# A change to a kernel

A Trainium2 kernel in raw Bass. Each change is traced through the code before it is run; then its result is given, and at the end why.

## The inputs

From the reference program:

~~~python
D_MODEL = 1024
BATCH = 1
SEQ = 512
DEPTH = 1
DIFF_HEADS = 4
DIFF_QK_DIM = 64
DIFF_V_DIM = 2 * DIFF_QK_DIM
DIFF_WIDTH = DIFF_HEADS * DIFF_V_DIM
MOBA_HEADS = 8
MOBA_HEAD_DIM = 64
MOBA_WIDTH = MOBA_HEADS * MOBA_HEAD_DIM
MOBA_BLOCK = 256
MOBA_TOPK = 3
MOBA_Q_CHUNK = 16
MIX_WIDTH = DIFF_WIDTH + MOBA_WIDTH
IN_WIDTH = 4 * DIFF_WIDTH + 4 * MOBA_WIDTH
N_BUCKETS = 32
MAX_DISTANCE = 128
N_BIAS_HEADS = DIFF_HEADS + MOBA_HEADS
Q_BLOCK = 128
NORM_EPS = 1e-6
SUBLN_EPS = 1e-5
NEG = -1e30
kernel_name = "hymba_diff_moba_hybrid"
_drawn_inputs = setup_inputs
def setup_inputs(seed: int = 0) -> dict:
    key = jax.random.key(seed)
    ks = jax.random.split(key, 8)
    x = jax.random.normal(ks[0], (BATCH, SEQ, D_MODEL), jnp.float32)
    norm_pre_g = 1.0 + 0.02 * jax.random.normal(ks[1], (DEPTH, D_MODEL), jnp.float32)
    w_in = jax.random.normal(ks[2], (DEPTH, D_MODEL, IN_WIDTH), jnp.float32) * D_MODEL ** -0.5
    diff_lambda = 0.1 * jax.random.normal(ks[3], (DEPTH, 4, DIFF_QK_DIM), jnp.float32)
    diff_subln_g = 1.0 + 0.02 * jax.random.normal(ks[4], (DEPTH, DIFF_V_DIM), jnp.float32)
    w_out = jax.random.normal(ks[5], (DEPTH, MIX_WIDTH, D_MODEL), jnp.float32) * MIX_WIDTH ** -0.5
    norm_post_g = 1.0 + 0.02 * jax.random.normal(ks[6], (DEPTH, D_MODEL), jnp.float32)
    rel_bias = 0.2 * jax.random.normal(ks[7], (N_BUCKETS, N_BIAS_HEADS), jnp.float32)
    return {"x": x, "norm_pre_g": norm_pre_g, "w_in": w_in, "diff_lambda": diff_lambda,
            "diff_subln_g": diff_subln_g, "w_out": w_out, "norm_post_g": norm_post_g,
            "rel_bias": rel_bias}
def setup_inputs(seed=0):
    import zlib
    import numpy as np
    out = dict(_drawn_inputs(seed))
    spreads = {}
    factors = {'diff_lambda': 8.0, 'diff_subln_g': 4.119, 'norm_post_g': 3.88}
    for name, (base, spread) in spreads.items():
        noise = np.random.default_rng([zlib.crc32(name.encode()), seed]).standard_normal(out[name].shape)
        drawn = base * np.exp(spread * noise) if base else spread * noise
        out[name] = __import__('jax').numpy.asarray(drawn.astype(out[name].dtype))
    for name, factor in factors.items():
        out[name] = (out[name] * factor).astype(out[name].dtype)
    return out
~~~

## The kernel

This version passes the check below. Parts that the changes do not touch are left out, as marked.

~~~python
import math
from contextlib import ExitStack
import concourse.bass as bass
from concourse import mybir
def bass_hymba_diff_moba_layer(
    nc: bass.Bass,
    x: bass.AP,
    norm_pre_g: bass.AP,
    w_in: bass.AP,
    diff_lambda: bass.AP,
    diff_subln_g: bass.AP,
    w_out: bass.AP,
    norm_post_g: bass.AP,
    rel_bias: bass.AP,
    out: bass.AP,
):
    fp32 = mybir.dt.float32
    fp16 = mybir.dt.float16
    ALU = mybir.AluOpType
    ACT = mybir.ActivationFunctionType
    P = 128
    SEQ, DM = x.shape[1], x.shape[2]
    TILES = SEQ // P
    KT = DM // P
    WIDTH = SEQ
    DH = 64
    CHUNKS = WIDTH // P
    DIFF_HEADS = 4
    HEADS = rel_bias.shape[1]
    BUCKETS = rel_bias.shape[0]
    MAX_DISTANCE = 128
    NORM_EPS, SUBLN_EPS = 1e-6, 1e-5
    LAMBDA_INIT = 0.8 - 0.6 * math.exp(-0.3 * 0)
    MASKED = -3e38
    W_SCALE = 64.0
    Q_SCALE = DH ** -0.5 / W_SCALE
    U_SCALE = 1.0 / W_SCALE
    ROOT_MEAN = DM ** -0.5
    GATE_SCALE = 2.0 * W_SCALE
    D = WIDTH
    GROUPS = [("v", 0, 2 * D), ("q", 0, 0), ("k", 0, D), ("v", 1, 6 * D), ("q", 1, 4 * D), ("k", 1, 5 * D),
              ("g", 1, 7 * D), ("g", 0, 3 * D)]
    IN_UNITS = len(GROUPS) * TILES
    Y_UNITS = 2 * TILES
    UNITS = IN_UNITS + Y_UNITS
    QUARTERS = 4 * (len(GROUPS) + 2)
    DOWN = list(range(TILES - 1, -1, -1))
    def unit_of(u):
        if u >= IN_UNITS:
            y = u - IN_UNITS
            return "y", y % 2, DOWN[y // 2], len(GROUPS) + y % 2
        kind, region, _ = GROUPS[u // TILES]
        i = u % TILES
        return kind, region, DOWN[i] if kind == "g" else i, u // TILES
    UNIT = {unit_of(u)[:3]: u for u in range(UNITS)}
    STEPS = [(r, t, c) for r in range(2) for t in DOWN for c in range(CHUNKS)]
    NSTEP = len(STEPS)
    SLOTS = NSTEP + 2
    HALF = NSTEP // 2
    FIRST_UNITS = 3 * TILES
    shares = [(2, 1)] * HALF + [(2, 2)] * (HALF // 2) + [(1, 1)] * (HALF // 2) + [(2, 2), (0, 2)]
    quarters = iter((u, q) for u in range(FIRST_UNITS, UNITS) for q in range(4))
    FILL = [tuple([next(quarters) for _ in range(n)] for n in share) for share in shares]
    FILL_END = [[u for part in FILL[j] for u, q in part if q == 3] for j in range(SLOTS)]
    WARM_UP = (8, 2, 8)
    XRES_SLOT = NSTEP - 7
    FILL_LAST = list(quarters)
    LAST_UNITS = [u for u, q in FILL_LAST if q == 3]
    SPLIT_AHEAD = 4
    SPLIT_AT_UNIT = [[u + SPLIT_AHEAD] if u < 2 * TILES else [2 * u - SPLIT_AHEAD, 2 * u - SPLIT_AHEAD + 1]
                     for u in range(FIRST_UNITS)]
    SPLIT_SLOTS = [j for j in range(6 * TILES) if j not in (4, 6, 10, 14)]
    SPLIT_IN_SLOT = [[5 * TILES + n for n, slot in enumerate(SPLIT_SLOTS) if slot == j] for j in range(SLOTS)]
    AT_HALF = {HALF + 4 * (i + 1) + 2 + half: (DOWN[i], half) for i in range(TILES - 1) for half in range(2)}
    AT_ORDER = [(t, half) for t in DOWN for half in range(2)]
    def at_bank(t, half):
        return ((2 * TILES - 1 - t) + (half if t == 0 else 0)) % 2
    TWICE_SLOT = {4 * m - 3: m for m in range(1, 2 * TILES)}
    K_UNITS = [u for u in range(IN_UNITS) if unit_of(u)[0] == "k"]
    POST_SLOT = {STEPS[i][:2]: i + 2 for i in range(NSTEP) if i % 4 == 3}
    PT_ORDER_X = [("x", 0, 0), ("x", 0, 1), ("x", 2, 0)]
    SCORE_USES_X = 2
    PT_ORDER = list(PT_ORDER_X)
# ... lines 84 to 86 left out
    PT_USE = {k: n for n, k in enumerate(PT_ORDER)}
    X_USES = len(PT_ORDER_X)
    X_PARTS = [2] + [1] * (TILES - 1)
    def x_count(t, part=0):
        return sum(X_PARTS[:t]) + part + 1
    def pt_use(*key):
        return PT_USE[key] - X_USES
# ... lines 94 to 97 left out
    ROW = SEQ + P
    bias_rows = nc.dram_tensor("bias_rows", (HEADS, ROW), fp32, kind="Internal")
    strip_view = bass.AP(tensor=bias_rows, offset=0, ap=[[1, P], [ROW, HEADS], [1, SEQ]])
    def first_distance(b):
        exact = BUCKETS // 2
        if b <= exact:
            return b
        return next(n for n in range(exact, SEQ + 1)
                    if n == SEQ or min(exact + int(math.log(n / exact) / math.log(MAX_DISTANCE / exact)
                                                   * (BUCKETS - exact)), BUCKETS - 1) >= b)
    ctx = ExitStack()
    with ctx:
        def sb(name, shape, dt=fp32):
            return ctx.enter_context(nc.sbuf_tensor(name, shape, dt))
        def sem(name):
            return ctx.enter_context(nc.semaphore(name))
# ... lines 114 to 119 left out
        y_sb = area[:, 2 * DM:4 * DM].rearrange("p (b d) -> p b d", b=2)
        stage = sb("stage", [P, 4, 2 * WIDTH])
        w_hi = sb("w_hi", [P, 3, KT, WIDTH], fp16)
        w_lo = sb("w_lo", [P, 3, KT, WIDTH], fp16)
        q_hi = sb("q_hi", [P, 2 * CHUNKS, SEQ], fp16)
        q_lo = sb("q_lo", [P, 2 * CHUNKS, SEQ], fp16)
        at_hi = q_hi[:, 0:CHUNKS, :].rearrange("p c (e s) -> p (c e) s", s=P).rearrange("p (b e) s -> p b e s", b=2)
        at_lo = q_lo[:, 0:CHUNKS, :].rearrange("p c (e s) -> p (c e) s", s=P).rearrange("p (b e) s -> p b e s", b=2)
# ... lines 128 to 134 left out
        g_row = sb("g_row", [P, DM])
        g_rows = g_row[0:KT, 0:P]
        g_cols = sb("g_cols", [P, KT])
# ... lines 138 to 152 left out
        minus_half = sb("minus_half", [P, 4])
        x_sq = sb("x_sq", [P, TILES])
        x_half_sq = sb("x_half_sq", [P, 1])
        x_ms = sb("x_ms", [P, TILES])
        x_rstd = sb("x_rstd", [P, TILES])
        sub_sq = sb("sub_sq", [P, TILES, DIFF_HEADS])
        sub_ms = sb("sub_ms", [P, TILES, DIFF_HEADS])
        sub_rstd = sb("sub_rstd", [P, TILES, DIFF_HEADS])
        y_sq = sb("y_sq", [P, TILES, 2])
        y_part = sb("y_part", [P, TILES])
        y_ms = sb("y_ms", [P, TILES])
        y_rstd = sb("y_rstd", [P, TILES])
        bias_area = q_twice[0:HEADS, :, :, :, :].rearrange("p b m c s -> p (b m c s)").bitcast(fp32)
        row_sb = bias_area[:, 0:ROW]
        rel_t = bias_area[:, ROW:ROW + BUCKETS]
        unit_ps = ctx.enter_context(nc.psum_tensor("unit_ps", [P, 2, 512], fp32))
        score_ps = ctx.enter_context(nc.psum_tensor("score_ps", [P, 2, 512], fp32))
        pt_ps = ctx.enter_context(nc.psum_tensor("pt_ps", [P, 2, 512], fp32))
        o_ps = ctx.enter_context(nc.psum_tensor("o_ps", [P, 2, 512], fp32))
        xt_banks = [pt_ps, score_ps]
        def x_part(t, part):
            n = KT // X_PARTS[t]
            banks = xt_banks[t % 2][:, part:part + 2 // X_PARTS[t], :]
            return (ht[:, :, part * n:(part + 1) * n, t * P:(t + 1) * P],
                    banks.rearrange("p b (k s) -> p (b k) s", s=P))
# ... lines 178 to 180 left out
        g_scaled = sem("g_scaled")
        gpost_loaded = sem("gpost_loaded")
        small_loaded = sem("small_loaded")
        rel_loaded = sem("rel_loaded")
        rows_stored = sem("rows_stored")
        strips_loaded = sem("strips_loaded")
        w_loaded = [sem(f"w_loaded{i}") for i in range(4)]
        xres_loaded = sem("xres_loaded")
        stored = [sem(f"stored{i}") for i in range(2)]
        stored_last = sem("stored_last")
        split_hi = sem("split_hi")
        split_lo = sem("split_lo")
        consts_ready = sem("consts_ready")
        ident_zero = sem("ident_zero")
        x_squared = sem("x_squared")
        x_half_squared = sem("x_half_squared")
        x_mean = sem("x_mean")
        x_rstd_ready = sem("x_rstd_ready")
        xs_ready = sem("xs_ready")
        ht_hi_ready = sem("ht_hi_ready")
        ht_ready = sem("ht_ready")
        unit_done = sem("unit_done")
        unit_read = sem("unit_read")
        unit_freed = sem("unit_freed")
        q_doubled = sem("q_doubled")
        k_paired = sem("k_paired")
        row_built = sem("row_built")
        row_masked = sem("row_masked")
        lam_dots = sem("lam_dots")
        lam_exps = sem("lam_exps")
        lam_ready = sem("lam_ready")
        score_ready = sem("score_ready")
        logits_ready = sem("logits_ready")
# ... lines 214 to 231 left out
        at_ready = sem("at_ready")
        y_weighted = sem("y_weighted")
        y_squared = sem("y_squared")
        y_part_ready = sem("y_part_ready")
        y_mean = sem("y_mean")
        y_rstd_ready = sem("y_rstd_ready")
# ... lines 238 to 241 left out
        def _(sp):
            def load_quarter(n):
                if n >= 4:
                    sp.wait_ge(split_lo, n - 3)
                g, k = n // 4, 2 * (n % 4)
                if g < len(GROUPS):
                    col = GROUPS[g][2]
                    src = w_in_v[:, k:k + 2, col:col + WIDTH]
                else:
                    col = (g - len(GROUPS)) * WIDTH
                    src = w_out_v[:, k:k + 2, col:col + WIDTH]
                sp.dma_start(stage[:, n % 4, :].rearrange("p (k n) -> p k n", k=2), src)\
                    .then_inc(w_loaded[n % 4], 16)
            def double_queries(m):
                r, t, _ = STEPS[4 * m]
                if m:
                    sp.wait_ge(q_doubled, 64 * m)
                if m >= 2:
                    sp.wait_ge(score_ready, SCORE_USES_X + 4 * (m - 1))
                sp.wait_ge(unit_freed, UNIT["q", r, CHUNKS - 1] + 1)
                for head in range(2):
                    src = q_hi[head * DH:(head + 1) * DH, r * CHUNKS:(r + 1) * CHUNKS, t * P:(t + 1) * P]
                    for half in range(2):
                        sp.dma_start(q_twice[half * DH:(half + 1) * DH, m % 2, head, :, :], src)\
                            .then_inc(q_doubled, 16)
            def pair_keys(u):
                _, r, c, _ = unit_of(u)
                sp.wait_ge(unit_freed, u + 1)
                if K_UNITS.index(u):
                    sp.wait_ge(k_paired, 64 * K_UNITS.index(u))
                for head in range(2):
                    for part in range(2):
                        half = (head + part) % 2
                        sp.dma_start(k_pair[half * DH:(half + 1) * DH, head, r * CHUNKS + c, :],
                                     k_natural[head * DH:(head + 1) * DH, u % 2, part, :]).then_inc(k_paired, 16)
            def load_x(t):
                sp.dma_start(x_sb[:, t, :], x_v[t]).then_inc(x_loaded[t], 16)
# ... lines 279 to 298 left out
            sp.wait_ge(g_turned, 1)
            sp.dma_start(g_row[:, :], norm_post_g[0].partition_broadcast(P)).then_inc(gpost_loaded, 16)
            for u in range(1, FIRST_UNITS):
                for n in SPLIT_AT_UNIT[u]:
# ... lines 303 to 307 left out
            for j in range(SLOTS):
# ... lines 309 to 316 left out
                if j == XRES_SLOT:
                    sp.wait_ge(split_lo, QUARTERS)
                    sp.dma_start(stage[:, :, :], x[0].rearrange("(t p) d -> p t d", p=P))\
                        .then_inc(xres_loaded, 16)
            for i, t in enumerate(DOWN[:-1]):
                sp.wait_ge(y_ready, i + 1)
                sp.dma_start(out_v[t], y_sb[:, t % 2, :]).then_inc(stored[t % 2], 16)
            for half in range(2):
                cols = slice(half * WIDTH, (half + 1) * WIDTH)
                sp.wait_ge(y_ready, TILES + half)
                sp.dma_start(out_v[0][:, cols], y_sb[:, 0, cols]).then_inc(stored_last, 16)
            sp.wait_ge(stored[0], 16)
            sp.wait_ge(stored[1], 16 * 2)
            sp.wait_ge(stored_last, 16 * 2)
        @block.gpsimd
        def _(pool):
            nc.gpsimd.memset(ident[:, :], 0.0).then_inc(ident_zero, 1)
            nc.gpsimd.memset(minus_half[:, :], -0.5).then_inc(consts_ready, 1)
            pool.wait_ge(ident_zero, 1)
            nc.gpsimd.affine_select(out=ident[:, :], in_=ident[:, :], compare_op=ALU.not_equal, fill=1.0,
                                    base=0, pattern=[[-1, P]], channel_multiplier=1).then_inc(consts_ready, 1)
            pool.wait_ge(consts_ready, 2)
            for t in range(TILES):
                pool.wait_ge(x_squared, t + 1)
                if t == 0:
                    pool.wait_ge(x_half_squared, 1)
                    nc.gpsimd.tensor_tensor(x_ms[:, 0:1], x_sq[:, 0:1], x_half_sq[:, :], ALU.add)\
                        .then_inc(x_mean, 1)
                else:
                    nc.gpsimd.tensor_scalar(x_ms[:, t:t + 1], x_sq[:, t:t + 1], NORM_EPS, 1.0,
                                            ALU.add, ALU.mult).then_inc(x_mean, 1)
                pool.wait_ge(x_mean, t + 1)
                nc.gpsimd.tensor_tensor(x_rstd[:, t:t + 1], x_ms[:, t:t + 1], minus_half[:, 0:1],
                                        ALU.pow).then_inc(x_rstd_ready, 1)
            nc.gpsimd.memset(row_sb[:, 0:P - 1], MASKED).then_inc(row_masked, 1)
            pool.wait_ge(rel_loaded, 16)
            for b in range(BUCKETS):
                lo = first_distance(b)
                hi = first_distance(b + 1) if b + 1 < BUCKETS else SEQ + 1
                last = nc.gpsimd.tensor_copy(row_sb[:, P - 1 + lo:P - 1 + hi],
                                             rel_t[:, b:b + 1].to_broadcast([HEADS, hi - lo]))
                if b == BUCKETS - 1:
                    last.then_inc(row_built, 1)
            pool.wait_ge(small_loaded, 32)
            keep = (1.0 - LAMBDA_INIT) ** 2
            for i, t in enumerate(DOWN):
                pool.wait_ge(sub_squared, DIFF_HEADS * (i + 1))
                nc.gpsimd.tensor_scalar(sub_ms[:, t, :], sub_sq[:, t, :], 1.0 / (2 * DH * keep),
                                        SUBLN_EPS / keep, ALU.mult, ALU.add).then_inc(sub_mean, 1)
                pool.wait_ge(sub_mean, i + 1)
                nc.gpsimd.tensor_tensor(sub_rstd[:, t, :], sub_ms[:, t, :], minus_half[:, :],
                                        ALU.pow).then_inc(sub_rstd_ready, 1)
                pool.wait_ge(sub_rstd_ready, i + 1)
                rows = gates[:, 0, t, :].rearrange("p (h d) -> p h d", h=DIFF_HEADS)
                nc.gpsimd.tensor_tensor(rows, rows, sub_rstd[:, t, :].unsqueeze(2).to_broadcast([P, DIFF_HEADS, P]),
                                        ALU.mult).then_inc(sub_scaled, 1)
                pool.wait_ge(sub_scaled, i + 1)
                nc.gpsimd.tensor_tensor(rows, rows, subln[:, :].unsqueeze(1).to_broadcast([P, DIFF_HEADS, P]),
                                        ALU.mult).then_inc(diff_normed, 1)
            for i, t in enumerate(DOWN):
                pool.wait_ge(y_squared, 2 * i + 1)
                nc.gpsimd.tensor_scalar(y_part[:, t:t + 1], y_sq[:, t, 0:1], NORM_EPS * W_SCALE ** 2, 1.0,
                                        ALU.add, ALU.mult).then_inc(y_part_ready, 1)
                pool.wait_ge(y_part_ready, i + 1)
                pool.wait_ge(y_squared, 2 * (i + 1))
                nc.gpsimd.tensor_tensor(y_ms[:, t:t + 1], y_sq[:, t, 1:2], y_part[:, t:t + 1],
                                        ALU.add).then_inc(y_mean, 1)
                pool.wait_ge(y_mean, i + 1)
                nc.gpsimd.tensor_tensor(y_rstd[:, t:t + 1], y_ms[:, t:t + 1], minus_half[:, 0:1],
                                        ALU.pow).then_inc(y_rstd_ready, 1)
        @block.tensor
        def _(pe):
            def x_transposes(t, part=0):
                pe.wait_ge(xs_ready, x_count(t, part))
                if t >= 2:
                    pe.wait_ge(ht_ready, x_count(t - 2, X_PARTS[t - 2] - 1))
                n = KT // X_PARTS[t]
                for k in range(part * n, (part + 1) * n):
                    last = nc.tensor.transpose(xt_banks[t % 2][:, k // 4, (k % 4) * P:(k % 4 + 1) * P],
                                               x_sb[:, t, k * P:(k + 1) * P], ident[:, :])
                last.then_inc(pt_ready if t % 2 == 0 else score_ready, 1)
            def warm_up(n):
                for _ in range(n):
                    nc.tensor.matmul(unit_ps[:, 1, 0:P], ident[:, :], ident[:, :], start=True, stop=True)
            def unit_quarter(u, q):
                kind, half, i, g = unit_of(u)
                bank = unit_ps[:, u % 2, :]
                if q == 0:
                    if u >= IN_UNITS + 2:
                        pe.wait_ge(y_weighted, u - 1 - IN_UNITS)
                    elif u >= 2:
                        pe.wait_ge(unit_freed, u - 1)
                    if kind == "y":
                        pe.wait_ge(at_ready, 2 * (TILES - i))
                    else:
                        pe.wait_ge(ht_ready, x_count(i if kind in "vg" else TILES - 1))
                if (u, q) == (0, 2):
                    pe.wait_ge(ht_ready, 2)
                pe.wait_ge(split_lo, 4 * g + q + 1)
                for k in (2 * q, 2 * q + 1):
                    wh, wl = w_hi[:, g % 3, k, :], w_lo[:, g % 3, k, :]
                    if kind in "qk":
                        cols = slice(i * P, (i + 1) * P)
                        terms = [(wh[:, cols], ht[:, 0, k, :]), (wh[:, cols], ht[:, 1, k, :]),
                                 (wl[:, cols], ht[:, 0, k, :])]
                    elif kind == "y":
                        ah, al = at_hi[:, i % 2, k, :], at_lo[:, i % 2, k, :]
                        terms = [(ah, wh), (ah, wl), (al, wh)]
                    else:
                        rows = slice(i * P, (i + 1) * P)
                        hh, hl = ht[:, 0, k, rows], ht[:, 1, k, rows]
                        terms = [(hh, wh), (hh, wl), (hl, wh)]
                    for n, (a, b) in enumerate(terms):
                        last = nc.tensor.matmul(bank, a, b, start=(k == 0 and n == 0),
                                                stop=(k == KT - 1 and n == 2))
                if q == 3:
                    last.then_inc(unit_done, 1)
            def scores(i):
                r, t, c = STEPS[i]
                ch, n = r * CHUNKS + c, (t + 1) * P
                pe.wait_ge(q_doubled, 64 * (i // 4 + 1))
                pe.wait_ge(unit_freed, UNIT["q", r, c] + 1)
                pe.wait_ge(k_paired, 64 * (K_UNITS.index(UNIT["k", r, c]) + 1))
                if i >= 1:
                    pe.wait_ge(logits_ready, 2 * i)
                rows = slice(t * P, (t + 1) * P)
                for m in range(2):
                    nc.tensor.matmul(score_ps[:, m, 0:n], q_twice[:, (i // 4) % 2, m, c, :],
                                     k_pair[:, m, ch, 0:n], start=True, stop=False)
                for m in range(2):
                    part = slice(m * DH, (m + 1) * DH)
                    last = nc.tensor.matmul(score_ps[:, m, 0:n], q_lo[part, ch, rows],
                                            k_pair[part, m, ch, 0:n], start=False, stop=True)
                last.then_inc(score_ready, 1)
            def p_transposes(i):
                r, t, c = STEPS[i]
                if r == 0:
                    pe.wait_ge(combined, i + 1)
                else:
                    pe.wait_ge(exp_done, 2 * (i + 1))
                if pt_use("p", i):
                    pe.wait_ge(pt_freed, pt_use("p", i))
                for m in range(1 + r):
                    for k in range(t + 1):
                        cols = slice(k * P, (k + 1) * P)
                        last = nc.tensor.transpose(pt_ps[:, m, cols], probs[:, i % 2, m, cols], ident[:, :])
                last.then_inc(pt_ready, 1)
            def values(i):
                r, t, c = STEPS[i]
                o = i // 4
                if i % 4 == 0 and o >= 2:
                    pe.wait_ge(o_freed, o - 1)
                pe.wait_ge(unit_freed, UNIT["v", r, t] + 1)
                pe.wait_ge(pt_freed, pt_use("p", i) + 1)
                width = 2 * DH // (1 + r)
                for m in range(1 + r):
                    col = c * P + m * width
                    src = slice(r * WIDTH + col, r * WIDTH + col + width)
                    for k in range(t + 1):
                        ks = slice(k * P, (k + 1) * P)
                        ph, pl = pt_hi[:, i % 2, m, ks], pt_lo[:, i % 2, m, ks]
                        for n, (a, b) in enumerate(((ph, v_hi), (ph, v_lo), (pl, v_hi))):
                            last = nc.tensor.matmul(o_ps[:, o % 2, col:col + width], a, b[:, k, src],
                                                    start=(k == 0 and n == 0), stop=(k == t and n == 2))
                last.then_inc(values_done, 1)
            def a_transposes(t, half):
                pe.wait_ge(gated, TILES - t)
                pe.wait_ge(diff_gated, TILES - t)
                n = AT_ORDER.index((t, half))
                if half and t:
                    pe.wait_ge(at_ready, n)
                for e in range(CHUNKS):
                    cols = slice(e * P, (e + 1) * P)
                    last = nc.tensor.transpose(o_ps[:, at_bank(t, half), cols], gates[:, half, t, cols],
                                               ident[:, :])
                last.then_inc(at_turned, 1)
            pe.wait_ge(consts_ready, 2)
            warm_up(WARM_UP[0])
            pe.wait_ge(gpre_loaded, 16)
            nc.tensor.transpose(unit_ps[:, 0, 0:KT], g_rows[:, :], ident[0:KT, 0:KT]).then_inc(g_turned, 1)
            warm_up(WARM_UP[1])
            for part in range(X_PARTS[0]):
# ... lines 499 to 514 left out
                if j >= 2:
                    values(j - 2)
                if 1 <= j <= NSTEP:
                    p_transposes(j - 1)
                for u, q in FILL[j][1]:
                    unit_quarter(u, q)
            for half in range(2):
                a_transposes(0, half)
            for u, q in FILL_LAST:
                unit_quarter(u, q)
        @block.scalar
        def _(act):
            last_square = []
            def square(dst, src, done, count, scale=ROOT_MEAN):
                if last_square:
                    act.wait_ge(*last_square.pop())
                n = src.shape[-1]
                nc.scalar.activation(junk[:, 0:n], src, ACT.Square, scale=scale, accum_out=dst).then_inc(done, 1)
                last_square.append((done, count))
            def split(n):
                g, k = n // 4, 2 * (n % 4)
                act.wait_ge(w_loaded[n % 4], 16 * (n // 4 + 1))
                if g >= 3:
                    act.wait_ge(unit_done, 4 * (g - 2))
                src = stage[:, n % 4, :].rearrange("p (k n) -> p k n", k=2)
                if g < len(GROUPS):
                    if n == 0:
                        act.wait_ge(g_scaled, 1)
                    nc.scalar.activation(w_hi[:, g % 3, k, :], src[:, 0, :], ACT.Copy, scale=g_cols[:, k:k + 1])
                    nc.scalar.activation(w_hi[:, g % 3, k + 1, :], src[:, 1, :], ACT.Copy,
                                         scale=g_cols[:, k + 1:k + 2]).then_inc(split_hi, 1)
                else:
                    nc.scalar.activation(w_hi[:, g % 3, k:k + 2, :], src, ACT.Copy,
                                         scale=W_SCALE).then_inc(split_hi, 1)
            def unit(u):
                kind, r, i, g = unit_of(u)
                act.wait_ge(unit_done, u + 1)
                if kind == "y":
                    square(y_sq[:, i, r:r + 1], unit_ps[:, u % 2, :], y_squared, u - IN_UNITS + 1)
                    return
                src = unit_ps[:, u % 2, :]
                if kind == "g":
                    act.wait_ge(unit_freed, u - 1)
                    act.wait_ge(logits_ready, NSTEP)
                    if r == 0 and TILES - 1 - i >= 2:
                        act.wait_ge(diff_gated, TILES - 2 - i)
                    ins = nc.scalar.activation(tanh_sb[:, u % 2, :], src, ACT.Tanh, scale=0.5 * U_SCALE)
                elif kind == "v":
                    ins = nc.scalar.activation(v_hi[:, i, r * WIDTH:(r + 1) * WIDTH], src, ACT.Copy,
                                               scale=U_SCALE)
                elif kind == "q":
                    ins = nc.scalar.activation(q_hi[:, r * CHUNKS + i, :], src, ACT.Copy, scale=Q_SCALE)
                else:
                    if K_UNITS.index(u) >= 2:
                        act.wait_ge(k_paired, 64 * (K_UNITS.index(u) - 1))
                    ins = nc.scalar.activation(k_natural[:, u % 2, 0, :], src, ACT.Copy, scale=U_SCALE)
                ins.then_inc(unit_read, 1)
            def x_hi(t, part=0):
                if t % 2 == 0:
                    act.wait_ge(pt_ready, PT_USE["x", t, part] + 1)
                else:
                    act.wait_ge(score_ready, t // 2 + 1)
                dst, src = x_part(t, part)
                nc.scalar.activation(dst[:, 0], src, ACT.Copy).then_inc(ht_hi_ready, 1)
            def exps(i):
                r, t, c = STEPS[i]
                n = (t + 1) * P
                if i >= 2:
                    act.wait_ge(pt_ready, PT_USE["p", i - 2] + 1)
                for m in range(2):
                    act.wait_ge(logits_ready, 2 * i + m + 1)
                    nc.scalar.activation(probs[:, i % 2, m, 0:n], neglog[:, i % 2, m, 0:n], ACT.Exp,
                                         bias=negmax[:, i, m:m + 1], scale=-1.0,
                                         accum_out=sums[:, i, m:m + 1]).then_inc(exp_done, 1)
            def p_hi(i):
                r, t, c = STEPS[i]
                n = (t + 1) * P
                if i >= 2:
                    act.wait_ge(values_done, i - 1)
                act.wait_ge(pt_ready, PT_USE["p", i] + 1)
                nc.scalar.activation(pt_hi[:, i % 2, 0:1 + r, 0:n], pt_ps[:, 0:1 + r, 0:n],
                                     ACT.Copy).then_inc(pt_read, 1)
            def a_hi(t, half):
                n = AT_ORDER.index((t, half))
                act.wait_ge(at_turned, n + 1)
                if t < 2:
                    act.wait_ge(unit_done, UNIT["y", 1, t + 2] + 1)
                nc.scalar.activation(at_hi[:, t % 2, half * CHUNKS:(half + 1) * CHUNKS, :],
                                     o_ps[:, at_bank(t, half), :].rearrange("p (e s) -> p e s", s=P),
                                     ACT.Copy, scale=1.0 / GATE_SCALE).then_inc(at_read, 1)
            def x_square(t):
                act.wait_ge(x_loaded[t], 16)
                square(x_sq[:, t:t + 1], x_sb[:, t, 0:DM // X_PARTS[t]], x_squared, t + 1)
            x_square(0)
            split(0)
            x_hi(0, 0)
            x_hi(0, 1)
            split(1)
            x_square(1)
            split(2)
            split(3)
            x_square(2)
            x_hi(1)
            x_square(3)
            for u in range(FIRST_UNITS):
                if u + 2 < TILES:
                    x_hi(u + 2)
                for n in SPLIT_AT_UNIT[u]:
                    split(n)
                unit(u)
                if u == 2:
                    act.wait_ge(lam_dots, 2)
                    nc.scalar.activation(lam_exp[:, :], lam_dot[:, :], ACT.Exp).then_inc(lam_exps, 1)
            for j in range(SLOTS):
# ... lines 629 to 638 left out
                for (r, t), s in POST_SLOT.items():
                    if s == j - 1 and r == 0:
                        act.wait_ge(o_freed, TILES - t)
                        for h in range(DIFF_HEADS):
                            square(sub_sq[:, t, h:h + 1], gates[:, 0, t, h * P:(h + 1) * P], sub_squared,
                                   DIFF_HEADS * (TILES - 1 - t) + h + 1, scale=1.0)
            for half in range(2):
                a_hi(0, half)
            for u in LAST_UNITS:
                unit(u)
        @block.vector
        def _(dve):
            def split(n):
                g, k = n // 4, 2 * (n % 4)
                dve.wait_ge(split_hi, n + 1)
                src = stage[:, n % 4, :].rearrange("p (k n) -> p k n", k=2)
                if g < len(GROUPS):
                    nc.vector.scalar_tensor_tensor(w_lo[:, g % 3, k, :], src[:, 0, :], g_cols[:, k:k + 1],
                                                   w_hi[:, g % 3, k, :], ALU.mult, ALU.subtract)
                    nc.vector.scalar_tensor_tensor(w_lo[:, g % 3, k + 1, :], src[:, 1, :],
                                                   g_cols[:, k + 1:k + 2], w_hi[:, g % 3, k + 1, :], ALU.mult,
                                                   ALU.subtract).then_inc(split_lo, 1)
                else:
                    nc.vector.scalar_tensor_tensor(w_lo[:, g % 3, k:k + 2, :], src, W_SCALE,
                                                   w_hi[:, g % 3, k:k + 2, :], ALU.mult,
                                                   ALU.subtract).then_inc(split_lo, 1)
            def unit(u):
                kind, r, i, g = unit_of(u)
                src = unit_ps[:, u % 2, :]
                if kind == "y":
                    dve.wait_ge(y_squared, u - IN_UNITS + 1)
                    if u == IN_UNITS:
                        dve.wait_ge(gpost_loaded, 16)
                    if i < 2:
                        dve.wait_ge(stored[i % 2], 16)
                    cols = slice(r * WIDTH, (r + 1) * WIDTH)
                    nc.vector.tensor_tensor(y_sb[:, i % 2, cols], src, g_row[:, cols], ALU.mult)\
                        .then_inc(y_weighted, 1)
                    return
                dve.wait_ge(unit_read, u + 1)
                if kind == "g" and r == 0:
                    nc.vector.scalar_tensor_tensor(tanh_sb[:, u % 2, :], tanh_sb[:, u % 2, :], 1.0, src,
                                                   ALU.add, ALU.mult).then_inc(unit_freed, 1)
                    dve.wait_ge(unit_freed, u + 1)
                    dve.wait_ge(diff_normed, TILES - i)
                    nc.vector.tensor_tensor(gates[:, 0, i, :], gates[:, 0, i, :], tanh_sb[:, u % 2, :],
                                            ALU.mult).then_inc(diff_gated, 1)
                    return
                if kind == "g":
                    dve.wait_ge(k_paired, 64 * len(K_UNITS))
                    ins = nc.vector.scalar_tensor_tensor(gates[:, r, i, :], tanh_sb[:, u % 2, :], 1.0, src,
                                                         ALU.add, ALU.mult)
                else:
                    if kind == "v":
                        hi, lo = (a[:, i, r * WIDTH:(r + 1) * WIDTH] for a in (v_hi, v_lo))
                    elif kind == "q":
                        hi, lo = (a[:, r * CHUNKS + i, :] for a in (q_hi, q_lo))
                    else:
                        hi, lo = k_natural[:, u % 2, 0, :], k_natural[:, u % 2, 1, :]
                    ins = nc.vector.scalar_tensor_tensor(lo, src, Q_SCALE if kind == "q" else U_SCALE, hi,
                                                         ALU.mult, ALU.subtract)
                ins.then_inc(unit_freed, 1)
            def x_norm(t, part=0):
                dve.wait_ge(x_rstd_ready, t + 1)
                n = DM // X_PARTS[t]
                cols = slice(part * n, (part + 1) * n)
                nc.vector.tensor_scalar(x_sb[:, t, cols], x_sb[:, t, cols], x_rstd[:, t:t + 1], 1.0,
                                        ALU.mult, ALU.mult).then_inc(xs_ready, 1)
            def x_lo(t, part=0):
                dve.wait_ge(ht_hi_ready, x_count(t, part))
                dst, src = x_part(t, part)
                nc.vector.tensor_tensor(dst[:, 1], src, dst[:, 0], ALU.subtract).then_inc(ht_ready, 1)
            def logits(i):
                r, t, c = STEPS[i]
                n = (t + 1) * P
                if i >= 2:
                    dve.wait_ge(exp_done, 2 * (i - 1))
                dve.wait_ge(score_ready, SCORE_USES_X + i + 1)
                for m in range(2):
                    h = c if r == 0 else DIFF_HEADS + 2 * c + m
                    nc.vector.tensor_tensor_reduce(out=neglog[:, i % 2, m, 0:n], in0=score_ps[:, m, 0:n],
                                                   in1=strips[:, h, 0:n][:, ::-1], scale=-1.0, scalar=-MASKED,
                                                   op0=ALU.add, op1=ALU.min,
                                                   accum_out=negmax[:, i, m:m + 1]).then_inc(logits_ready, 1)
            def normalizers(i):
                r, t, c = STEPS[i]
                n = (t + 1) * P
                dve.wait_ge(exp_done, 2 * (i + 1))
                nc.vector.reciprocal(rsums[:, i, :], sums[:, i, :]).then_inc(rsum_ready, 1)
                if r == 0:
                    dve.wait_ge(rsum_ready, i + 1)
                    if i == 0:
                        dve.wait_ge(lam_ready, 1)
                    nc.vector.scalar_tensor_tensor(ratio[:, i:i + 1], rsums[:, i, 1:2], neglam[:, :],
                                                   sums[:, i, 0:1], ALU.mult, ALU.mult).then_inc(ratio_ready, 1)
                    dve.wait_ge(ratio_ready, i + 1)
                    p0, p1 = probs[:, i % 2, 0, 0:n], probs[:, i % 2, 1, 0:n]
                    nc.vector.scalar_tensor_tensor(p0, p1, ratio[:, i:i + 1], p0, ALU.mult,
                                                   ALU.add).then_inc(combined, 1)
            def p_lo(i):
                r, t, c = STEPS[i]
                n = (t + 1) * P
                dve.wait_ge(pt_read, pt_use("p", i) + 1)
                nc.vector.tensor_tensor(pt_lo[:, i % 2, 0:1 + r, 0:n], pt_ps[:, 0:1 + r, 0:n],
                                        pt_hi[:, i % 2, 0:1 + r, 0:n], ALU.subtract).then_inc(pt_freed, 1)
            def a_lo(t, half):
                dve.wait_ge(at_read, AT_ORDER.index((t, half)) + 1)
                chunks = slice(half * CHUNKS, (half + 1) * CHUNKS)
                nc.vector.scalar_tensor_tensor(
                    at_lo[:, t % 2, chunks, :].rearrange("p e s -> p (e s)"), o_ps[:, at_bank(t, half), :],
                    1.0 / GATE_SCALE, at_hi[:, t % 2, chunks, :].rearrange("p e s -> p (e s)"), ALU.mult,
                    ALU.subtract).then_inc(at_ready, 1)
            def head_rows(r, t, dst):
                i0 = r * HALF + 4 * (TILES - 1 - t)
                o = i0 // 4
                dve.wait_ge(values_done, i0 + 4)
                dve.wait_ge(rsum_ready, i0 + 4)
                heads = DIFF_HEADS * (1 + r)
                f = rsums[:, i0:i0 + 4, 0] if r == 0 else rsums[:, i0:i0 + 4, :].rearrange("p i m -> p (i m)")
                nc.vector.tensor_tensor(dst.rearrange("p (h d) -> p h d", h=heads),
                                        o_ps[:, o % 2, :].rearrange("p (h d) -> p h d", h=heads),
                                        f.unsqueeze(2).to_broadcast([P, heads, WIDTH // heads]),
                                        ALU.mult).then_inc(o_freed, 1)
            def gate_moba(t):
                i = TILES - 1 - t
                if i:
                    dve.wait_ge(gated, i)
                head_rows(1, t, heads_out[:, :])
                dve.wait_ge(o_freed, TILES + i + 1)
                nc.vector.tensor_tensor(gates[:, 1, t, :], heads_out[:, :], gates[:, 1, t, :],
                                        ALU.mult).then_inc(gated, 1)
            def finish_rows(t):
                i = TILES - 1 - t
                parts = 1 if t else 2
                dve.wait_ge(y_weighted, 2 * (i + 1))
                dve.wait_ge(y_rstd_ready, i + 1)
                if i == 0:
                    dve.wait_ge(xres_loaded, 16)
                for part in range(parts):
                    cols = slice(part * DM // parts, (part + 1) * DM // parts)
                    nc.vector.scalar_tensor_tensor(y_sb[:, t % 2, cols], y_sb[:, t % 2, cols],
                                                   y_rstd[:, t:t + 1], stage[:, t, cols], ALU.mult,
                                                   ALU.add).then_inc(y_ready, 1)
            dve.wait_ge(x_loaded[0], 16)
            nc.vector.tensor_tensor_reduce(out=heads_out[:, :], in0=x_sb[:, 0, DM // 2:], in1=x_sb[:, 0, DM // 2:],
                                           scale=1.0 / DM, scalar=NORM_EPS, op0=ALU.mult, op1=ALU.add,
                                           accum_out=x_half_sq[:, :]).then_inc(x_half_squared, 1)
            dve.wait_ge(g_turned, 1)
            nc.vector.tensor_scalar(g_cols[:, :], unit_ps[:, 0, 0:KT], W_SCALE, 1.0, ALU.mult,
                                    ALU.mult).then_inc(g_scaled, 1)
            dve.wait_ge(g_scaled, 1)
            x_norm(0, 0)
            x_norm(0, 1)
            split(0)
            x_lo(0, 0)
            x_lo(0, 1)
            split(1)
            x_norm(1)
            split(2)
            split(3)
            x_norm(2)
            x_lo(1)
            x_norm(3)
            dve.wait_ge(small_loaded, 32)
            dve.wait_ge(x_half_squared, 1)
            for i in range(2):
                nc.vector.tensor_tensor_reduce(out=heads_out[:, i * DH:(i + 1) * DH], in0=lam_in[:, 2 * i, :],
                                               in1=lam_in[:, 2 * i + 1, :], scale=1.0, scalar=0.0,
                                               op0=ALU.mult, op1=ALU.add,
                                               accum_out=lam_dot[:, i:i + 1]).then_inc(lam_dots, 1)
            for u in range(FIRST_UNITS):
# ... lines 810 to 849 left out
_INS = ["x", "norm_pre_g", "w_in", "diff_lambda", "diff_subln_g", "w_out", "norm_post_g", "rel_bias"]
def kernel(**inputs):
# ... lines 852 to 857 left out
    for name in _INS:
        a = _np.ascontiguousarray(inputs[name])
        arrays[f"in_{name}_dram"] = a
        args.append(nc.dram_tensor(f"in_{name}_dram", a.shape, _mybir.dt.from_np(a.dtype),
                                   kind="ExternalInput").ap())
    shape = arrays["in_x_dram"].shape
    args.append(nc.dram_tensor("out_dram", shape, _mybir.dt.float32, kind="ExternalOutput").ap())
# ... lines 865 to 868 left out
~~~

## The check

Each version is built for the chip and then run in the instruction-level simulator with its race detector on. The run must end, and the outputs must be finite and agree with the reference within bounds. A version can fail by a data race, a semaphore race, a deadlock, NaN or inf, wrong values, a read of memory that it has not written, or a refusal by the build. The simulator fills memory that was never written with NaN and refuses most reads of bytes that still belong to an earlier tile. The race detector takes semaphore waits and drains, with what follows from them, as order. Queue order serves between TensorE's matmuls and transposes, except in the row-tile case below; on another engine it does not order a compute instruction's write after an earlier compute instruction's read, whatever the distance. It also counts as data races, when nothing orders them, two engines on one PSUM bank and 32-partition quadrant, reads included; two matmuls from different row tiles of one tiling mode into one bank and quadrant; and two Pool instructions in which different Q7 cores both read or both write the same 16 partitions, the cores being counted from each operand's start partition. A wait on an engine's compute instruction covers its earlier compute instructions. Most reads of SBUF or PSUM bytes last written under another tensor's name are refused, padding included.

## Change 1, to the kernel above

~~~diff
--- before.py
+++ after.py
@@ -66,6 +66,8 @@
     XRES_SLOT = NSTEP - 7
     FILL_LAST = list(quarters)
     LAST_UNITS = [u for u, q in FILL_LAST if q == 3]
+    HALF_COLS = WIDTH // 2
+    POOL_SPLITS = [1, 3]
     SPLIT_AHEAD = 4
     SPLIT_AT_UNIT = [[u + SPLIT_AHEAD] if u < 2 * TILES else [2 * u - SPLIT_AHEAD, 2 * u - SPLIT_AHEAD + 1]
                      for u in range(FIRST_UNITS)]
@@ -161,6 +163,8 @@
         y_sq = sb("y_sq", [P, TILES, 2])
         y_part = sb("y_part", [P, TILES])
         y_ms = sb("y_ms", [P, TILES])
+        y_last_sq = sb("y_last_sq", [P, 1])
+        y_last_ms = sb("y_last_ms", [P, 1])
         y_rstd = sb("y_rstd", [P, TILES])
         bias_area = q_twice[0:HEADS, :, :, :, :].rearrange("p b m c s -> p (b m c s)").bitcast(fp32)
         row_sb = bias_area[:, 0:ROW]
@@ -190,6 +194,7 @@
         stored_last = sem("stored_last")
         split_hi = sem("split_hi")
         split_lo = sem("split_lo")
+        pool_split_hi = sem("pool_split_hi")
         consts_ready = sem("consts_ready")
         ident_zero = sem("ident_zero")
         x_squared = sem("x_squared")
@@ -200,6 +205,7 @@
         ht_hi_ready = sem("ht_hi_ready")
         ht_ready = sem("ht_ready")
         unit_done = sem("unit_done")
+        last_half_done = sem("last_half_done")
         unit_read = sem("unit_read")
         unit_freed = sem("unit_freed")
         q_doubled = sem("q_doubled")
@@ -336,6 +342,15 @@
             nc.gpsimd.affine_select(out=ident[:, :], in_=ident[:, :], compare_op=ALU.not_equal, fill=1.0,
                                     base=0, pattern=[[-1, P]], channel_multiplier=1).then_inc(consts_ready, 1)
             pool.wait_ge(consts_ready, 2)
+            def split_hi_part(n):
+                g, k = n // 4, 2 * (n % 4)
+                pool.wait_ge(g_scaled, 1)
+                pool.wait_ge(w_loaded[n % 4], 16 * (n // 4 + 1))
+                src = stage[:, n % 4, :].rearrange("p (k n) -> p k n", k=2)
+                for half in range(2):
+                    last = nc.gpsimd.tensor_scalar(w_hi[:, g % 3, k + half, :], src[:, half, :],
+                                                   g_cols[:, k + half:k + half + 1], 1.0, ALU.mult, ALU.mult)
+                last.then_inc(pool_split_hi, 1)
             for t in range(TILES):
                 pool.wait_ge(x_squared, t + 1)
                 if t == 0:
@@ -348,6 +363,8 @@
                 pool.wait_ge(x_mean, t + 1)
                 nc.gpsimd.tensor_tensor(x_rstd[:, t:t + 1], x_ms[:, t:t + 1], minus_half[:, 0:1],
                                         ALU.pow).then_inc(x_rstd_ready, 1)
+                if t < len(POOL_SPLITS):
+                    split_hi_part(POOL_SPLITS[t])
             nc.gpsimd.memset(row_sb[:, 0:P - 1], MASKED).then_inc(row_masked, 1)
             pool.wait_ge(rel_loaded, 16)
             for b in range(BUCKETS):
@@ -382,6 +399,14 @@
                 nc.gpsimd.tensor_tensor(y_ms[:, t:t + 1], y_sq[:, t, 1:2], y_part[:, t:t + 1],
                                         ALU.add).then_inc(y_mean, 1)
                 pool.wait_ge(y_mean, i + 1)
+                if t == 0:
+                    pool.wait_ge(y_squared, 2 * TILES + 1)
+                    nc.gpsimd.tensor_tensor(y_last_ms[:, :], y_last_sq[:, :], y_ms[:, 0:1],
+                                            ALU.add).then_inc(y_mean, 1)
+                    pool.wait_ge(y_mean, TILES + 1)
+                    nc.gpsimd.tensor_tensor(y_rstd[:, 0:1], y_last_ms[:, :], minus_half[:, 0:1],
+                                            ALU.pow).then_inc(y_rstd_ready, 1)
+                    break
                 nc.gpsimd.tensor_tensor(y_rstd[:, t:t + 1], y_ms[:, t:t + 1], minus_half[:, 0:1],
                                         ALU.pow).then_inc(y_rstd_ready, 1)
         @block.tensor
@@ -431,6 +456,20 @@
                                                 stop=(k == KT - 1 and n == 2))
                 if q == 3:
                     last.then_inc(unit_done, 1)
+            def last_unit():
+                _, _, i, g = unit_of(UNITS - 1)
+                pe.wait_ge(y_weighted, UNITS - 2 - IN_UNITS)
+                pe.wait_ge(at_ready, 2 * TILES)
+                pe.wait_ge(split_lo, 4 * (g + 1))
+                for half in range(2):
+                    cols = slice(half * HALF_COLS, (half + 1) * HALF_COLS)
+                    for k in range(KT):
+                        wh, wl = w_hi[:, g % 3, k, cols], w_lo[:, g % 3, k, cols]
+                        ah, al = at_hi[:, i % 2, k, :], at_lo[:, i % 2, k, :]
+                        for n, (a, b) in enumerate(((ah, wh), (ah, wl), (al, wh))):
+                            last = nc.tensor.matmul(unit_ps[:, (UNITS - 1) % 2, cols], a, b,
+                                                    start=(k == 0 and n == 0), stop=(k == KT - 1 and n == 2))
+                    last.then_inc(last_half_done, 1)
             def scores(i):
                 r, t, c = STEPS[i]
                 ch, n = r * CHUNKS + c, (t + 1) * P
@@ -521,7 +560,9 @@
             for half in range(2):
                 a_transposes(0, half)
             for u, q in FILL_LAST:
-                unit_quarter(u, q)
+                if u < UNITS - 1:
+                    unit_quarter(u, q)
+            last_unit()
         @block.scalar
         def _(act):
             last_square = []
@@ -548,6 +589,12 @@
                                          scale=W_SCALE).then_inc(split_hi, 1)
             def unit(u):
                 kind, r, i, g = unit_of(u)
+                if u == UNITS - 1:
+                    for half, dst in enumerate((y_sq[:, i, r:r + 1], y_last_sq[:, :])):
+                        act.wait_ge(last_half_done, half + 1)
+                        square(dst, unit_ps[:, u % 2, half * HALF_COLS:(half + 1) * HALF_COLS], y_squared,
+                               u - IN_UNITS + 1 + half)
+                    return
                 act.wait_ge(unit_done, u + 1)
                 if kind == "y":
                     square(y_sq[:, i, r:r + 1], unit_ps[:, u % 2, :], y_squared, u - IN_UNITS + 1)
@@ -606,15 +653,13 @@
                 act.wait_ge(x_loaded[t], 16)
                 square(x_sq[:, t:t + 1], x_sb[:, t, 0:DM // X_PARTS[t]], x_squared, t + 1)
             x_square(0)
-            split(0)
             x_hi(0, 0)
             x_hi(0, 1)
-            split(1)
+            split(0)
             x_square(1)
             split(2)
-            split(3)
+            x_hi(1)
             x_square(2)
-            x_hi(1)
             x_square(3)
             for u in range(FIRST_UNITS):
                 if u + 2 < TILES:
@@ -650,7 +695,10 @@
         def _(dve):
             def split(n):
                 g, k = n // 4, 2 * (n % 4)
-                dve.wait_ge(split_hi, n + 1)
+                if n in POOL_SPLITS:
+                    dve.wait_ge(pool_split_hi, POOL_SPLITS.index(n) + 1)
+                else:
+                    dve.wait_ge(split_hi, n + 1 - sum(m < n for m in POOL_SPLITS))
                 src = stage[:, n % 4, :].rearrange("p (k n) -> p k n", k=2)
                 if g < len(GROUPS):
                     nc.vector.scalar_tensor_tensor(w_lo[:, g % 3, k, :], src[:, 0, :], g_cols[:, k:k + 1],
@@ -665,6 +713,14 @@
             def unit(u):
                 kind, r, i, g = unit_of(u)
                 src = unit_ps[:, u % 2, :]
+                if u == UNITS - 1:
+                    for half in range(2):
+                        dve.wait_ge(last_half_done, half + 1)
+                        cols = slice(half * HALF_COLS, (half + 1) * HALF_COLS)
+                        ycols = slice(r * WIDTH + half * HALF_COLS, r * WIDTH + (half + 1) * HALF_COLS)
+                        nc.vector.tensor_tensor(y_sb[:, i % 2, ycols], src[:, cols], g_row[:, ycols], ALU.mult)\
+                            .then_inc(y_weighted, 1)
+                    return
                 if kind == "y":
                     dve.wait_ge(y_squared, u - IN_UNITS + 1)
                     if u == IN_UNITS:
@@ -770,7 +826,7 @@
             def finish_rows(t):
                 i = TILES - 1 - t
                 parts = 1 if t else 2
-                dve.wait_ge(y_weighted, 2 * (i + 1))
+                dve.wait_ge(y_weighted, 2 * (i + 1) + (t == 0))
                 dve.wait_ge(y_rstd_ready, i + 1)
                 if i == 0:
                     dve.wait_ge(xres_loaded, 16)
@@ -789,15 +845,15 @@
             dve.wait_ge(g_scaled, 1)
             x_norm(0, 0)
             x_norm(0, 1)
-            split(0)
             x_lo(0, 0)
             x_lo(0, 1)
+            split(0)
             split(1)
             x_norm(1)
             split(2)
+            x_lo(1)
             split(3)
             x_norm(2)
-            x_lo(1)
             x_norm(3)
             dve.wait_ge(small_loaded, 32)
             dve.wait_ge(x_half_squared, 1)
~~~

### Trace

1. Hunks in order.
- `HALF_COLS` = 256, `POOL_SPLITS` = [1, 3].
- New tiles `y_last_sq`, `y_last_ms`, each [128, 1].
- New semaphores `pool_split_hi`, `last_half_done`.
- Pool `split_hi_part(n)`: reads `stage`, `g_cols`, writes `w_hi`; called after tiles t = 0, 1.
- Pool tail, t = 0: adds `y_last_sq` into `y_last_ms`, then writes `y_rstd[:, 0:1]`.
- PE `last_unit`: the last unit in two column halves of `unit_ps[:, (UNITS - 1) % 2]`, one `last_half_done` increment each; `unit_quarter` skips that unit.
- ACT `unit`: two squares for the last unit.
- ACT prologue: drops `split(1)` and `split(3)`, moves `split(0)`, `x_hi(1)`.
- DVE `split`: new wait counts.
- DVE `unit`: two half multiplies for the last unit.
- `finish_rows`: `y_weighted` count for t = 0.
- DVE prologue: `x_lo` calls moved.

2. Constants. TILES = 4, KT = 8, IN_UNITS = 32, UNITS = 40. `unit_of(39)`: y = 7, so kind "y", r = 1, i = `DOWN[3]` = 0, g = 9. The bank is 39 % 2 = 1. FILL starts at unit 12 and takes 16·3 + 8·4 + 8·2 + 4 + 2 = 102 of 112 quarters. FILL_LAST holds ten: (37,2), (37,3), all of 38, all of 39. LAST_UNITS = [37, 38, 39], so unit 39 is wholly replaced by `last_unit`.

3. Is `split_hi` counted correctly? ACT now increments for n = 0, 2, 4, 5, and so on, giving 1, 2, 3, 4. DVE waits `n + 1 - sum(m < n ...)`: n = 0 gives 1, n = 2 gives 2, n = 4 gives 3, n = 39 gives 38. `pool_split_hi` is 1 after n = 1 and 2 after n = 3, and DVE waits for exactly those. The counts agree.

4. Pool split accesses. For n = 1, k = 2: it writes `w_hi[:, 0, 2:4]` after `g_scaled` ≥ 1 and `w_loaded[1]` ≥ 16. All operands are SBUF and start at partition 0. The Trainium skill, "GPSIMD Engine Reference", gives each core its own 16 partitions for ordinary compute, so no cores cross. The refill of `stage[:, 1]` (n = 5) waits `split_lo` ≥ 2, which follows DVE `split(1)`, which follows `pool_split_hi` ≥ 1. PE reads `w_hi` after `split_lo` ≥ 4g + q + 1. Both orders hold. Whether the builder accepts an fp16 output with a pointer scalar on Pool, the Trainium skill does not say; that stays open. The removed ACT calls take only `w_loaded[1]` and `w_loaded[3]` ≥ 16 with them, and ACT's `split(5)`, `split(7)` wait for 32.

5. Does the reordered prologue close a cycle? Pool order: rstd0, split 1, rstd1, split 3, rstd2, rstd3.
- `g_scaled` needs only `g_turned`.
- ACT `x_hi(0, ·)` needs PE transposes after DVE `x_norm(0, ·)`, which needs rstd0.
- DVE `x_lo(0, ·)`, `split(0)`, `split(1)` are then met.
- ACT `x_square(1)` gives rstd1, so DVE runs `x_norm(1)` and `split(2)`.
- ACT `x_hi(1)` waits `score_ready` ≥ 1, that is PE `x_transposes(1)`, now ahead of `x_square(2)`.
- DVE `split(3)` and `x_norm(2)` now come after `x_lo(1)`.

PE's prologue order (lines 499 to 514) is left out. `xt_banks` puts tile 2 on `pt_ps` and tile 1 on `score_ps`. A cycle would need PE to issue `x_transposes(2)` or quarter (0,3) before `x_transposes(1)`; the printed lines do not decide this.

6. PE `last_unit`, entry waits. `y_weighted` ≥ 40 − 2 − 32 = 6: unit 37 is y = 5, the sixth increment, the previous reader of bank 1; its DVE read follows ACT's square. `at_ready` ≥ 8 and `split_lo` ≥ 40 = QUARTERS match the old waits. The entry is ordered.

7. Accumulation bits. Half 0 writes columns 0:256 with 24 matmuls, the first with start. Half 1's start clears the bits of the whole bank, but by the Trainium skill, "PSUM — Partial Sum Buffer", it clears bits and not data, and matmuls complete in program order. Half 0 is finished by then, so its values survive.

8. Where do the halves lie? `unit_ps` is [128, 2, 512] fp32, 2 KiB per index, one bank each. Half 0 is bytes 0 to 1023 and half 1 bytes 1024 to 2047 of bank index 1, on all four quadrants.

9. Is ACT's first read ordered against PE's second half? ACT: `act.wait_ge(last_half_done, half + 1)`, then `square(dst, unit_ps[:, u % 2, 0:256], ...)`. It is released at `last_half_done` = 1. PE, after `last.then_inc(last_half_done, 1)`, goes straight into half = 1; the three waits of `last_unit` stand before the loop and none is inside it. Nothing makes the 24 matmuls into columns 256:512 wait for `y_squared` ≥ 8, and nothing makes the square wait for `last_half_done` ≥ 2. The same PSUM page states that a different address in the same bank and quadrant still collides, and the check counts two engines on one bank and quadrant as a race. A TensorE write and a ScalarE read of bank 1 are unordered on every schedule.

10. DVE's reads. `dve.wait_ge(last_half_done, half + 1)` releases the read of `src[:, 0:256]` at value 1 too, unordered with PE's half 1. The new branch also returns before `dve.wait_ge(y_squared, u - IN_UNITS + 1)`, the wait that kept DVE behind ACT on the bank. ACT and DVE both read bank 1 after the same increment, for half 0 and again for half 1, and reads against reads count. The dropped `stored[0]` ≥ 16 wait was already made by DVE for unit 38 (i = 0), so the `y_sb` write is covered.

11. Tail counts. `y_squared`: unit 38 gives 7, the halves give 8 and 9 (39 − 32 + 1 + half). Pool at i = 3 waits 7, 8, then 2·4 + 1 = 9 before reading `y_last_sq`, written by the second square. `y_mean` goes 4, then 5 = TILES + 1, which guards `y_last_ms`. `y_rstd_ready` ends at 4. `y_weighted` ends at 7 + 2 = 9, and `finish_rows(0)` waits 8 + 1 = 9. The sum is part + eps + both halves with the same ROOT_MEAN scale, so the arithmetic is unchanged. `unit_done` stops at 39; the printed waits reach at most 39 (ACT, unit 38), and the DVE tail is left out.

12. Weighing. The build risk on Pool (step 4) and the prologue cycle (step 5) would come earlier but are only possible, and no printed line shows them. The counts close. The bank conflicts of steps 9 and 10 are certain on every schedule once `last_half_done` reaches 1: PE writing bank 1 of `unit_ps` while ACT and DVE read it with no order among the three. The forecast is a data race of the PSUM bank kind in the last unit.

Verdict before the run: it fails with a data race (chance of passing: 2 in 100).

### Result

The version failed with a data race.

~~~text
PsumBankConflict: PSUM bank conflict (core 0): DVE READ(unit_ps) and the earlier PE WRITE(unit_ps) both use PSUM bank 1, partitions 0-31, and nothing orders them: the earlier instruction is PE instruction #1671 and engine DVE is only synchronized with PE instructions through #1651.
Prior Instruction I-2585 :  PE Matmult out=[dt.float32@unit_ps_set+768:[[1024, 128], [1, 256]]] in=[dt.float16@w_lo_set+3328:[[12288, 128], [1, 256]], dt.float16@q_hi_set+768:[[4096, 128], [1, 128]]] start_tensor_calc=False stop_tensor_calc=False tile_size=(128, 128) tile_position=(0, 0) 
Current Instruction I-3798 : DVE TensorTensor wait:S[last_half_done]>=1 out=[dt.float32@area_set+2560:[[4096, 128], [1, 256]]] in=[dt.float32@unit_ps_set+512:[[1024, 128], [1, 256]], dt.float32@g_row_set+512:[[1024, 128], [1, 256]]] op=AluOpType.mult  update:S[y_weighted]++1
~~~

## Trying a fix

Steps 9 and 10 found this: DVE reads half 0 at `unit_ps+512`, released by `last_half_done` ≥ 1, while PE #1671 writes half 1 at `+768`; DVE is synchronized only through #1651. A repair needs one bank per half, and DVE's reads behind ACT's squares.

~~~diff
--- before.py
+++ after.py
@@ -175,4 +175,5 @@
         o_ps = ctx.enter_context(nc.psum_tensor("o_ps", [P, 2, 512], fp32))
         xt_banks = [pt_ps, score_ps]
+        last_halves = [unit_ps[:, (UNITS - 1) % 2, 0:HALF_COLS], score_ps[:, 0, 0:HALF_COLS]]
         def x_part(t, part):
             n = KT // X_PARTS[t]
@@ -462,4 +463,5 @@
                 pe.wait_ge(at_ready, 2 * TILES)
                 pe.wait_ge(split_lo, 4 * (g + 1))
+                pe.wait_ge(logits_ready, 2 * NSTEP)
                 for half in range(2):
                     cols = slice(half * HALF_COLS, (half + 1) * HALF_COLS)
@@ -468,5 +470,5 @@
                         ah, al = at_hi[:, i % 2, k, :], at_lo[:, i % 2, k, :]
                         for n, (a, b) in enumerate(((ah, wh), (ah, wl), (al, wh))):
-                            last = nc.tensor.matmul(unit_ps[:, (UNITS - 1) % 2, cols], a, b,
+                            last = nc.tensor.matmul(last_halves[half], a, b,
                                                     start=(k == 0 and n == 0), stop=(k == KT - 1 and n == 2))
                     last.then_inc(last_half_done, 1)
@@ -593,5 +595,5 @@
                     for half, dst in enumerate((y_sq[:, i, r:r + 1], y_last_sq[:, :])):
                         act.wait_ge(last_half_done, half + 1)
-                        square(dst, unit_ps[:, u % 2, half * HALF_COLS:(half + 1) * HALF_COLS], y_squared,
+                        square(dst, last_halves[half], y_squared,
                                u - IN_UNITS + 1 + half)
                     return
@@ -716,8 +718,7 @@
                 if u == UNITS - 1:
                     for half in range(2):
-                        dve.wait_ge(last_half_done, half + 1)
-                        cols = slice(half * HALF_COLS, (half + 1) * HALF_COLS)
+                        dve.wait_ge(y_squared, u - IN_UNITS + 1 + half)
                         ycols = slice(r * WIDTH + half * HALF_COLS, r * WIDTH + (half + 1) * HALF_COLS)
-                        nc.vector.tensor_tensor(y_sb[:, i % 2, ycols], src[:, cols], g_row[:, ycols], ALU.mult)\
+                        nc.vector.tensor_tensor(y_sb[:, i % 2, ycols], last_halves[half], g_row[:, ycols], ALU.mult)\
                             .then_inc(y_weighted, 1)
                     return
~~~

Half 0 stays in `unit_ps` bank 1 and half 1 goes to `score_ps` index 0, whose last DVE reader is covered by `logits_ready` ≥ 64. DVE waits for `y_squared` 8 and 9, each raised by the ACT read of that half, so no two engines share a bank unordered. No PSUM is added, and no wait forms a cycle in the printed lines. The left-out DVE tail is the remaining risk; it is small, since the old run reached the last unit. Chance of passing: 92 in 100.

The patched version passed the check.

The run confirms that the build accepts the patched version and that it passes the whole check; it was not run on a chip. The patch cures the fault: PE can still compute half 1 while ACT and DVE work on half 0, now in different banks. It gives up DVE's reading a half at the same time as ACT, an overlap that one bank does not allow. The `logits_ready` wait was not tested alone. The sentence before the patch that a repair needs one bank per half is too strict: with one bank, ACT's wait for `last_half_done` ≥ 2 before its first read, and both of DVE's reads behind both of ACT's (`y_squared` ≥ 9 before DVE's first read), would also order the accesses, but PE's half 1 would no longer overlap the reads of half 0.

## Why change 1 failed

The deciding rule is in the check and in the Trainium skill, "PSUM — Partial Sum Buffer": two engines on one bank and quadrant must be ordered even on disjoint columns. Before the change, `unit_done` came after all of a unit's matmuls, and DVE waited on `y_squared`.

A chip would be harmed (not run): that page measures such overlaps raising `PSUM_COLLISION`, status 1004, with mostly wrong reads.

The trace in hindsight. Steps 8 to 10 decided it; step 10 names the reported pair. Step 5 has a false line, without effect: "`g_scaled` needs only `g_turned`"; DVE first waits `x_loaded[0]` ≥ 16. Step 5 rested on PE's left-out prologue and step 11 on the left-out DVE tail. The run reached the last unit, so the builder accepts Pool's fp16 `tensor_scalar` (step 4) and the prologue has no cycle (step 5). The ACT conflicts of steps 9 and 10 were not reported; they follow from the code, and the patched version lacks them.

To carry over. When a PSUM output is split into column parts that are signalled one by one, check whether the parts share a bank: if they do, a reader on another engine released after the first part can meet the matmuls of the next, unless a wait orders the two. In a new early-return branch, list the waits it skips, such as the one that kept DVE behind ACT on that bank.
